# A change to a kernel

A Trainium2 kernel in raw Bass. Each change is traced through the code before it is run; then its result is given, and at the end why.

## The inputs

From the reference program:

~~~python
D_MODEL = 1024
BATCH = 1
SEQ = 1024
DEPTH = 2
N_MEM = 256
EPS = 1e-6
CHUNK = 64
CONV_W = 4
GLA_HEADS = 4
GLA_DK = 64
GLA_DV = 128
GLA_KEY = GLA_HEADS * GLA_DK
GLA_VAL = GLA_HEADS * GLA_DV
GLA_GATE_RANK = 16
GLA_GATE_NORM = 16.0
LRU_WIDTH = D_MODEL // 2
LRU_BLOCKS = 4
LRU_BLOCK = LRU_WIDTH // LRU_BLOCKS
LRU_C = 8.0
AB_IN = 2 * GLA_KEY + 2 * GLA_VAL + GLA_GATE_RANK + 2 * LRU_WIDTH
AB_MIX = GLA_VAL + LRU_WIDTH
GDN_HEADS = 8
GDN_DK = 128
GDN_DV = 128
GDN_KEY = GDN_HEADS * GDN_DK
GDN_VAL = GDN_HEADS * GDN_DV
GDN_CONV_CH = 2 * GDN_KEY + GDN_VAL
GDN_IN = GDN_CONV_CH + GDN_VAL + 2 * GDN_HEADS
XA_HEADS = 4
XA_DH = D_MODEL // XA_HEADS
D_FF = 4 * D_MODEL
N_EVEN = (DEPTH + 1) // 2
N_ODD = DEPTH // 2
kernel_name = "hybrid_gla_rglru_gdn_memxattn_block"
F32 = jnp.float32
~~~

The reference program's inputs, by name, type and shape:

~~~text
x: float32 [1, 1024, 1024]
mem: float32 [1, 256, 1024]
mix_pre_g: float32 [2, 1024]
mix_post_g: float32 [2, 1024]
ab_w_in: float32 [1, 1024, 2576]
gla_gk_w2: float32 [1, 16, 256]
gla_gk_b: float32 [1, 256]
gla_norm_g: float32 [1, 128]
lru_conv_w: float32 [1, 4, 512]
lru_conv_b: float32 [1, 512]
lru_w_a: float32 [1, 4, 128, 128]
lru_b_a: float32 [1, 512]
lru_w_x: float32 [1, 4, 128, 128]
lru_b_x: float32 [1, 512]
lru_lambda: float32 [1, 512]
ab_w_out: float32 [1, 1024, 1024]
gdn_w_in: float32 [1, 1024, 4112]
gdn_conv_w: float32 [1, 4, 3072]
gdn_a_log: float32 [1, 8]
gdn_dt_bias: float32 [1, 8]
gdn_norm_g: float32 [1, 128]
gdn_w_out: float32 [1, 1024, 1024]
xa_pre_g: float32 [2, 1024]
xa_mem_g: float32 [2, 1024]
xa_post_g: float32 [2, 1024]
xa_w_q: float32 [2, 1024, 1024]
xa_w_kv: float32 [2, 1024, 2048]
xa_w_o: float32 [2, 1024, 1024]
mlp_pre_g: float32 [2, 1024]
mlp_post_g: float32 [2, 1024]
mlp_w1: float32 [2, 1024, 4096]
mlp_w2: float32 [2, 4096, 1024]
~~~

## The kernel

This version passes the check below. Parts that the changes do not touch are left out, as marked.

~~~python
from contextlib import ExitStack
import concourse.bass as bass
from concourse import mybir
F32 = mybir.dt.float32
F32R = mybir.dt.float32r
U8 = mybir.dt.uint8
ALU = mybir.AluOpType
ACT = mybir.ActivationFunctionType
AX_X = mybir.AxisListType.X
ds = bass.ds
P = 128
D = 1024
SEQ = 1024
KT = D // P
HALF = 512
# ... lines 16 to 18 left out
LEVELS = 7
# ... lines 20 to 24 left out
GDN_H = 8
# ... lines 26 to 34 left out
class Steps:
    AHEAD = 2
    def __init__(self, sem, names):
        self.sem, self.names, self.next = sem, names.split(), 0
    def credit(self, eng):
        self.eng = eng
        eng.sem_inc(self.sem, self.AHEAD * len(self.names))
    def at(self, name, i=0):
        return (i + self.AHEAD) * len(self.names) + (self.names.index(name) + 1)
    def done(self, ins, name, i=None):
        assert self.names[self.next] == name, (self.names[self.next], name)
        self.next = (self.next + 1) % len(self.names)
        ins.then_inc(self.sem, 1)
        if i is not None:
            self.eng.wait_ge(self.sem, self.at(name, i))
class Chain:
    def __init__(self, eng, sem):
        self.eng, self.sem, self.base, self.k = eng, sem, 0, 0
# ... lines 53 to 66 left out
        self.slot, self.prev, self.nth, self.after, self.lag = [], [], [], [], []
        self.at, self.by_hand = {}, set()
        self.ring, self.last, self.held, self.count = 0, {}, {}, {}
    def unit(self, width=1):
        if width == 2:
            self.ring += self.ring % 2
        banks = tuple((self.ring + k) % 4 for k in range(width))
        self.ring += width
        self.need.append(max(self.last.get(b, -1) for b in banks))
        for b in banks:
            self.last[b] = len(self.banks)
        self.banks.append(banks)
        return len(self.banks) - 1
# ... lines 80 to 95 left out
        plan.at[name] = (len(plan.slot), len(plan.banks))
# ... lines 97 to 133 left out
def build(nc, xT, memT, wstream, lru_w, gk_w2, pvec_in, consts_in, masks_in, outT):
# ... lines 135 to 137 left out
    with ExitStack() as ctx:
        def place(name, offset, shape, dt):
            return nc.alloc_sbuf_tensor_at(name, shape, dt, offset=base + offset)
        def sem(name):
            return ctx.enter_context(nc.semaphore(name))
# ... lines 143 to 152 left out
        masks = place("masks", 124416, [P, 2 * LEVELS + 2, P], U8)
        pvec = place("pvec", 126464, [P, N_COL + 2], F32)
        small = place("small", 127520, [P, 320], F32)
        sq = place("sq", 128800, [P, HALF], F32)
        work = place("work", WORK, [P, 20, SEQ], F32)
        hid = place("hid", WORK + 8 * UNIT, [P, MLP_T, 2, SEQ], F32R)
        hidf = place("hidf", WORK + 8 * UNIT, [P, MLP_T, 2, SEQ], F32)
        memhl = place("memhl", WORK + 12 * UNIT, [P, 2, KT * N_MEM], F32R)
        ps = ctx.enter_context(nc.psum_tensor("ps", [P, 8, HALF], F32))
# ... lines 162 to 168 stand in the diff
            return flat(work[:, t:t + n, :])
        def heads(t, n=GDN_H):
            return unit(t)[:, 0:n * P].rearrange("p (h n) -> p h n", h=n)
# ... lines 172 to 177 left out
        def bank(b, n=1):
            return flat(ps[:, b:b + n, :])
        def out_of(u):
            return bank(plan.banks[u][0], len(plan.banks[u]))
        E = [slice(e * HALF, (e + 1) * HALF) for e in range(2)]
# ... lines 183 to 190 left out
        def over(ap, n):
            return ap.unsqueeze(2).to_broadcast([P, ap.shape[1], n])
        def every(ap, n):
            return ap.unsqueeze(1).to_broadcast([P, n, ap.shape[1]])
# ... lines 195 to 203 left out
        act_chain, dve_chain = sem("act_chain"), sem("dve_chain")
# ... lines 205 to 222 left out
        gprep = Steps(sem("gla_prep"), "sub")
        gpool = Steps(sem("gla_pool"), "E")
        gsel = Steps(sem("gla_select"), "m0 L0 m1 L1 m2 L2 m3 L3 S")
        gexp = Steps(sem("gla_exp"), "exp stage")
        gev = Steps(sem("gla_evac"), "tr o")
        gpe = Steps(sem("gla_pe"), "tr L0 L1 L2 L3 o s")
# ... lines 229 to 234 left out
            sem("ba_t"), sem("ba_copy"), sem("ba_sig"), sem("ba_x"), sem("ba_exp"), sem("ba_g"), sem("ba_cum"),
            sem("ba_done"))
        inv = range(LEVELS - 1)
# ... lines 238 to 248 stand in the diff
        HEADS = [(0, 0), (1, 0), (0, 1), (1, 1), (2, 0), (3, 0), (2, 1), (3, 1)]
        READY = {"mix0": 0, "out0": KT, "xq0": 2 * KT, "xo0": 4 * KT, "mlp0": 5 * KT, "mix1": 7 * KT, "xq1": 9 * KT,
# ... lines 251 to 265 left out
        gla = {
# ... lines 267 to 275 left out
            "decay": [small[:, 308 + 2 * j:310 + 2 * j].unsqueeze(2) for j in range(2)],
        }
        gs = {name: small[:, 128 + 8 * k:128 + 8 * k + n] for name, k, n in
              (("rkq", 0, 16), ("dec", 2, 8), ("gd", 3, 8), ("egl", 4, 8), ("gl", 5, 8), ("egt", 6, 8), ("g", 7, 8),
               ("ro", 8, 8), ("oss", 9, 8), ("nb", 10, 8), ("bt", 11, 8), ("beg", 12, 8), ("rqs", 13, 8), ("egs", 14, 8))}
        def halves(ap, level):
            half = CH >> (level + 1)
            v = ap.rearrange("p h (n s t) -> p h n s t", s=2, t=half)
            return v[:, :, :, 0, :], v[:, :, :, 1, :]
# ... lines 285 to 290 stand in the diff
            half = CH >> (lv + 1)
            return ap.rearrange("p h (n s t) -> p h n s t", s=2, t=half)[:, :, :, 1, :]
        def gdn_chunks(link, prepare, finish, both, per):
# ... lines 294 to 340 left out
        def _(pool):
            def gla_prepare(c, j):
# ... lines 343 to 345 left out
                for level in range(LEVELS):
                    b_lo, b_up = halves(b, level)
                    e_lo, e_up = halves(e[:, level], level)
                    ref = b_lo[:, :, :, b_lo.shape[3] - 1:b_lo.shape[3]].to_broadcast(list(b_lo.shape))
                    tt(e_lo, ref, b_lo, ALU.subtract)
                    tt(e_up, b_up, ref, ALU.subtract)
                gprep.done(tt(e[:, 7], b[:, :, CH - 1:CH].to_broadcast([P, 2, CH]), b, ALU.subtract), "sub")
# ... lines 353 to 356 left out
                for level in range(LEVELS):
# ... lines 358 to 361 left out
            def gdn(p):
                pool.wait_ge(pact.sem, pact.at("L", p))
                ppool.done(nc.gpsimd.tensor_tensor(heads(5), heads(5), over(gs["nb"], CH), ALU.mult), "L")
                pool.wait_ge(fpe.sem, fpe.at("su", p - 1))
                ppool.done(nc.gpsimd.tensor_tensor(unit(18), unit(4), unit(0), ALU.mult), "qg")
                pool.wait_ge(pact.sem, pact.at("sc", p))
                pool.wait_ge(pdve.sem, pdve.at("kn", p))
                ppool.done(nc.gpsimd.tensor_tensor(heads(17), heads(7), over(gs["dec"], P), ALU.mult), "kd")
# ... lines 370 to 384 left out
        def _(eng):
# ... lines 386 to 388 left out
            def met():
                eng.sem_inc(act_waits, 1)
            def split_hi(n, arrived=0):
# ... lines 392 to 395 left out
                A(whi[s][:], wraw[s][:], ACT.Copy).then_inc(w_hi, 1)
# ... lines 397 to 421 left out
            def epilogue(u, t, e):
# ... lines 423 to 425 left out
                A(uh(t, e), out_of(u), ACT.Copy).then_inc(evac, 1)
            def hi(b, t, e, gain, k0):
                eng.wait_ge(h_new, 16 * b + 8 * e + t + 1)
                A(ph(t, 0, e), hh(t, e), ACT.Copy, scale=col(gain, k0 + t)).then_inc(hi_ready, 1)
# ... lines 430 to 466 left out
            def mem_norm_end(layer):
                eng.wait_ge(mem_stat, layer + 1)
                link(A(small[:, 0:N_MEM], bank(7)[:, 0:N_MEM], ACT.Ln, scale=1.0 / D, bias=eps_col))
                A(small[:, 0:N_MEM], small[:, 0:N_MEM], ACT.Exp, scale=-0.5).then_inc(mem_rstd, 1)
                eng.wait_ge(mem_n, layer + 1)
                A(memhl[:, 0, :], unit(8, 2), ACT.Copy).then_inc(mem_hi, 1)
            def first_parts():
                for t in range(KT):
                    eng.wait_ge(x_tile_in[t], 16)
                    A(part(t, 0), tile(hres, t), ACT.Copy, scale=col("mix_pre_g", t)).then_inc(hi_ready, 1)
                    first_square(tile(hres, t), t)
            def mixer_out(layer):
# ... lines 479 to 489 left out
                for k in range(2 * KT):
                    splits(u + k)
                    eng.wait_ge(unit_done, u + k + 1)
                    A(kv[:, k, :], out_of(u + k)[:, 0:N_MEM], ACT.Copy).then_inc(evac, 1)
# ... lines 494 to 504 left out
            def attention(layer):
# ... lines 506 to 516 left out
                def transposed(i):
                    eng.wait_ge(xa_t, k8 + i + 1)
                    A(pt, bank(6, 2), ACT.Copy).then_inc(xa_pt, 1)
                def result(i):
# ... lines 521 to 523 left out
                    A(act[:, 2 * h:2 * h + 2, 0, E[e]], work[:, 2 * h:2 * h + 2, E[e]], ACT.Copy).then_inc(hi_ready, 1)
# ... lines 525 to 561 left out
            def hidden(u, k, h0, g=0, per=0):
# ... lines 563 to 565 left out
                A(hid[:, t, 0, E[e]], hidf[:, t, 1, E[e]], ACT.Copy).then_inc(hid_hi, 1)
# ... lines 567 to 613 left out
            def mixer0():
# ... lines 615 to 642 left out
                for t in range(LRU_T):
                    eng.wait_ge(lru_in, t + 1)
                    A(unit(t), R(t), ACT.Exp, scale=small[:, 300 + t:301 + t])
                    A(R(t), R(t), ACT.Tanh, scale=small[:, 304 + t:305 + t]).then_inc(lru_decay, 1)
# ... lines 647 to 653 left out
                for t in range(GLA_H):
                    splits(ub + 4 + t)
                    eng.wait_ge(evac, ub + 4 + t + 1)
# ... lines 657 to 662 stand in the diff
                    eng.wait_ge(gpe.sem, gpe.at("L3", c - 2))
                    eng.wait_ge(gprep.sem, gprep.at("sub", c))
                    eng.wait_ge(gsel.sem, gsel.at("S", c - 2))
# ... lines 666 to 670 left out
                    met()
                    A(vs, work[:, 8:12, ds(c * CH, CH)], ACT.Copy)
                    A(gla["QS"][j], work[:, 4:6, ds(c * CH, CH)], ACT.Copy)
                    gexp.done(A(ks, work[:, 6:8, ds(c * CH, CH)], ACT.Copy), "stage", c)
                def finish(c, j):
                    eng.wait_ge(gpe.sem, gpe.at("tr", c))
                    A(gla["ktok"], bank(5)[:, 0:2 * P].rearrange("p (h n) -> p h n", h=2), ACT.Copy)
                    gev.done(A(gla["vtok"], bank(4).rearrange("p (h n) -> p h n", h=4), ACT.Copy), "tr", c)
                    eng.wait_ge(gpe.sem, gpe.at("o", c))
                    met()
                    gev.done(A(work[:, 8:12, ds(c * CH, CH)], bank(6).rearrange("p (h n) -> p h n", h=4), ACT.Copy),
# ... lines 682 to 685 left out
                eng.wait_ge(gsel.sem, gsel.at("S", NCH - 1))
# ... lines 687 to 697 left out
                for h in range(GLA_H):
                    eng.wait_ge(o_n, h + 1)
                    A(part(LRU_T + h, 0), unit(8 + h), ACT.Copy).then_inc(hi_ready, 1)
                split_hi(plan.at["out0"][0] + 3)
                eng.wait_ge(act_ready, 2 * KT)
            def mixer1():
# ... lines 704 to 739 left out
                beta = small[:, 64:128].rearrange("p (c h) -> p c h", c=NCH)
                ba = unit(9)[:, 0:128].rearrange("p (c k) -> p c k", c=NCH)
                A(beta, ba[:, :, 0:GDN_H], ACT.Sigmoid).then_inc(ba_sig, 1)
# ... lines 743 to 748 left out
                link.loop(GDN_H - 3, 0, lambda i: body(2, i))
                count["split"] += 4 * (GDN_H - 4)
                body(7)
                def in_dram(kind):
                    done = 16 + 32 * GDN_H
                    eng.wait_ge(stored[kind in (1, 2)], done - 16 if kind in (0, 1) else done)
                def load(kind, c):
                    eng.dma_start(heads(kind), qkvz[kind, :, :, ds(c * CH, CH)].rearrange("h p n -> p h n")) \
                        .then_inc(loaded[kind], 16)
                def loads(p):
                    eng.wait_ge(pdve.sem, pdve.at("at", p - 1))
# ... lines 760 to 762 left out
                def squares(p):
                    eng.wait_ge(ppe.sem, ppe.at(f"x{LEVELS - 2}1", p - 1))
                    eng.wait_ge(pdve.sem, pdve.at("dg", p))
                    eng.wait_ge(loaded[1], 16 * p + 16)
                    pact.done(A(unit(7), unit(1), ACT.Square), "sqk", p)
                    eng.wait_ge(loaded[0], 16 * p + 16)
                    pact.done(A(unit(14), unit(0), ACT.Square), "sqq", p)
                    eng.wait_ge(ppe.sem, ppe.at("nrm", p))
                    link(A(gs["rkq"], bank(4)[:, 0:16], ACT.Ln, bias=eps_col))
                    pact.done(A(gs["rkq"], gs["rkq"], ACT.Exp, scale=-0.5), "rk", p)
                def new_values(c):
                    eng.wait_ge(fpe.sem, fpe.at("vn", c))
                    fact.done(A(unit(16), bank(6, 2), ACT.Copy), "vn", c)
                def decays(p):
                    eng.wait_ge(pdve.sem, pdve.at("m", p))
                    pact.done(A(unit(4), bank(0, 2), ACT.Exp), "eg", p)
                    pact.done(A(unit(5), unit(5), ACT.Exp), "L", p)
                    pact.done(A(unit(6), unit(6), ACT.Exp, scale=-1.0), "LT", p)
                    A(gs["dec"], gs["gd"], ACT.Exp)
                    A(gs["egl"], gs["gl"], ACT.Exp)
                    pact.done(A(gs["egt"], gs["g"], ACT.Exp), "sc", p)
                    eng.wait_ge(ppe.sem, ppe.at("knt", p))
                    pact.done(A(unit(8), bank(2, 2), ACT.Copy), "knt", p)
                def output_squares(c):
                    eng.wait_ge(fdve.sem, fdve.at("o1", c))
                    eng.wait_ge(fpe.sem, fpe.at("su", c))
                    fact.done(A(unit(16), unit(19), ACT.Square), "osq", c)
                def output_rms(c):
# ... lines 791 to 799 stand in the diff
                        ms = slice(2 * g, 2 * g + 2)
                        eng.wait_ge(ppe.sem, ppe.at(f"q{n}{g}", p))
                        if last:
                            copy = A(Qt[:, ms, :], bank(2 * g)[:, 128 * g:128 * g + 128]
                                     .rearrange("p (m n) -> p m n", m=2), ACT.Copy)
                        else:
                            copy = A(Qc[:, :, ms, :], ps[:, 2 * g:2 * g + 2, 64 * g:64 * g + 64]
                                     .rearrange("p t (m n) -> p t m n", m=2), ACT.Copy)
                        pact.done(copy, f"q{n}{g}", p)
                        eng.wait_ge(ppe.sem, ppe.at(f"t{n}{g}", p))
                        pact.done(A(Xc[:, ms, :], bank(4 + g)[:, 256 * g:256 * g + 256]
                                    .rearrange("p (m n) -> p m n", m=2), ACT.Copy), f"t{n}{g}", p)
                    if last:
                        for r, at in T64:
                            copy = A(heads(13)[r, :, at], Zc[r], ACT.Copy)
                        pact.done(copy, "zd", p)
                def result_hi(c):
                    eng.wait_ge(fdve.sem, fdve.at("res", c))
                    met()
                    fact.done(A(act[:, :, 0, ds(c * CH, CH)], heads(19), ACT.Copy), "hi", c)
                def prepare(p):
                    for kind in (1, 0, 2):
                        in_dram(kind)
# ... lines 823 to 829 stand in the diff
                            loads(p + 1)
                    in_dram(3)
                def both(c, more):
                    load(3, c)
                    squares(c + 1)
# ... lines 835 to 841 stand in the diff
                            output_rms(c)
                            if more:
                                loads(c + 2)
# ... lines 845 to 849 left out
                def finish(c):
                    load(3, c)
                    new_values(c)
                    output_squares(c)
# ... lines 854 to 859 stand in the diff
            for t in range(KT):
                eng.dma_start(hres[:, t, :], xT[:, t, :]).then_inc(x_tile_in[t], 16)
            eng.dma_start(unit(10), lru_w).then_inc(lruw_in, 16)
            eng.dma_start(small[0:16, 0:256], gk_w2).then_inc(lruw_in, 16)
            eng.dma_start(unit(14, 2), masks_in.rearrange("p m n -> p (m n)")).then_inc(mask_in, 16)
            eng.wait_ge(const_in, 32)
            eng.wait_ge(cols_set, 2)
# ... lines 867 to 872 stand in the diff
            mixer0()
            for layer in range(2):
                if layer:
# ... lines 876 to 880 left out
        def _(eng):
            V = nc.vector
            TT, TS, STT = V.tensor_tensor, V.tensor_scalar, V.scalar_tensor_tensor
            link = Chain(eng, dve_chain)
            count = {"sq": 0, "adds": 0, "normed": 0, "split": 0}
            def met():
                eng.sem_inc(dve_waits, 1)
# ... lines 888 to 935 left out
            def first_lo():
                link(V.memset(unit(SSQ), 0.0))
# ... lines 938 to 956 left out
            def log1p(e, out, s, s2):
                link(TS(s, e, 2.0, None, ALU.add))
                link(V.reciprocal(s, s))
# ... lines 960 to 1023 left out
            def attention(layer):
# ... lines 1025 to 1047 left out
                def output(i):
                    h, e = HEADS[i]
                    eng.wait_ge(xa_v, k8 + i + 1)
                    V.tensor_copy(work[:, 2 * h:2 * h + 2, E[e]], ps[:, 6:8, :]).then_inc(xa_o, 1)
# ... lines 1052 to 1119 left out
            def mlp(layer):
# ... lines 1121 to 1132 left out
                def total(u, k, g=0, per=0, first=False):
                    t, e = k % 8, k // 8
                    eng.wait_ge(unit_done, per * g + (u + 8 + k + 1))
                    if first:
                        V.tensor_copy(uh(t, e), out_of(u + 8 + k)).then_inc(evac, 1)
# ... lines 1138 to 1207 left out
            def decay_rates():
# ... lines 1209 to 1214 left out
                TS(small[:, 304:308], small[:, 288:292], LRU_C, None, ALU.mult).then_inc(lru_lam, 1)
            def mixer0():
# ... lines 1217 to 1238 left out
                def gla_gate(hp):
# ... lines 1240 to 1245 left out
                    def scan(c):
                        b = gk[:, ds(c * CH, CH)]
                        V.tensor_tensor_scan(b, ones, b, 0.0, ALU.mult, ALU.add).then_inc(gk_cum, 1)
# ... lines 1249 to 1283 left out
                def finish(c, j):
# ... lines 1285 to 1291 left out
                    for pair in range(4):
                        eng.wait_ge(gpe.sem, gpe.at(f"L{pair}", c))
                        met()
                        for lv in range(2):
                            mask = masks[:, 2 * pair + lv, :].unsqueeze(1).unsqueeze(1).to_broadcast([P, 2, 2, CH])
                            data = ps[:, 2 * (pair % 2):2 * (pair % 2) + 2, lv * W2:(lv + 1) * W2] \
                                .rearrange("p a (b n) -> p a b n", b=2)
                            gsel.done(V.copy_predicated(at4, mask, data), f"L{pair}" if lv else f"m{pair}", c)
                            if not lv:
                                met()
                    eng.wait_ge(gpe.sem, gpe.at("s", c))
                    eng.wait_ge(gsel.sem, gsel.at("S", c - 1))
# ... lines 1304 to 1311 left out
                for t in range(LRU_T):
                    V.tensor_copy(part(t, 0), unit(t)).then_inc(hi_ready, 1)
# ... lines 1314 to 1326 left out
            def mixer1():
# ... lines 1328 to 1373 left out
                V.tensor_copy(grid(0, 16), heads_of(bank(4, 2))[:, :, 0:16]).then_inc(ba_copy, 1)
                eng.wait_ge(ba_copy, 1)
                dt = pvec[:, COL["gdn_dt_bias"]:COL["gdn_dt_bias"] + 8]
                TT(grid(128), grid(0, 16)[:, :, 8:16], every(dt, NCH), ALU.add).then_inc(ba_x, 1)
# ... lines 1378 to 1382 left out
                link(TT(grid(320), grid(320), every(grids[:, 256:264], NCH), ALU.mult))
                TS(grids[:, 512:576], grids[:, 320:384], -1.0, None, ALU.mult).then_inc(ba_g, 1)
                link.loop(GDN_H - 3, 9, lambda i: body(2, i))
                count["split"] += 4 * (GDN_H - 4)
                body(7)
                eng.wait_ge(silu_done, 3 * GDN_H + 3)
                eng.wait_ge(ba_cum, 1)
# ... lines 1390 to 1401 stand in the diff
                    V.tensor_copy(gs["egs"], gs["egl"])
                    TS(gs["rqs"], gs["rkq"][:, 8:16], float(P) ** -0.5, None, ALU.mult)
                    V.tensor_copy(gs["g"], small[:, ds(p * GDN_H, GDN_H)])
                    link(V.tensor_copy(gs["bt"], small[:, ds(p * GDN_H + 64, GDN_H)]))
                    TS(gs["nb"], gs["bt"], -1.0, None, ALU.mult)
                    pdve.done(TT(g, every(ident, GDN_H), over(gs["g"], CH), ALU.mult), "dg", p)
                def rhs(c):
                    on_pe(fpe, "ks", c)
                    link(TT(heads(19), heads_of(bank(6, 2)), over(gs["beg"], P), ALU.mult))
                    fdve.done(TT(unit(9), unit(9), unit(19), ALU.subtract), "r", c)
                def differences(p):
                    on_pe(ppe, "grow", p)
                    grow = heads_of(bank(0, 2))
                    V.tensor_copy(gs["gl"], grow[:, :, CH - 1:CH].rearrange("p h o -> p (h o)"))
# ... lines 1416 to 1418 left out
                    pdve.done(TS(unit(6), unit(4), 0.0, None, ALU.max), "m", p)
                def keys(p):
                    on_pe(ppe, "kt", p)
                    on_act(pact, "rk", p)
                    pdve.done(TT(heads(7), heads_of(bank(2, 2)), over(gs["rkq"][:, 0:8], P), ALU.mult), "kn", p)
                def values_(p):
                    on_pe(ppe, "vt", p)
                    pdve.done(TT(heads(9), heads_of(bank(4, 2)), over(gs["bt"], P), ALU.mult), "vb", p)
                def output_state(c, su_bank=0):
                    on_pe(fpe, "o", c)
                    fdve.done(TT(heads(19), heads_of(bank(6, 2)), over(gs["rqs"], P), ALU.mult), "o1", c)
                    link(TT(S, S, over(gs["egs"], P), ALU.mult))
# ... lines 1431 to 1439 stand in the diff
                    link(TT(LT, LT, every(masks[:, CAUSAL, :], GDN_H), ALU.mult))
                def output_squares(c):
                    on_act(fact, "osq", c)
                    fdve.done(V.tensor_reduce(gs["oss"], heads(16), AX_X, ALU.add), "ss", c)
                def matrix(p):
                    on_pool(ppool, "L", p)
# ... lines 1446 to 1455 stand in the diff
                def output_scaled(c):
                    on_act(fact, "ro", c)
                    fdve.done(TT(heads(19), heads(19), over(gs["ro"], P), ALU.mult), "o2", c)
                def level(p, n):
                    lv = LEVELS - 2 - n
                    w = 32 if lv else 64
                    for k in range(2):
                        on_pe(ppe, f"x{n}{k}", p)
                        met()
                        for o in range(2):
                            hs = slice(4 * k + o, 4 * k + 4, 2)
                            data = bank(2 * k + o)[:, 2 * w * k:2 * w * k + 2 * w]
                            if lv:
                                new = upper(Zc[:, hs, :], lv)
                                at = (lv - 1) % 2 * 64
                                mask = upper(masks[:, COMPACT + (lv - 1) // 2, at:at + 64].unsqueeze(1), lv) \
                                    .to_broadcast(list(new.shape))
                                copy = V.copy_predicated(new, mask, data.rearrange("p (m n t) -> p m n t", m=2,
                                                                                   t=new.shape[3]))
                            else:
                                copy = V.tensor_copy(Z[0:64, hs, 64:P],
                                                     data[0:64].rearrange("p (m n) -> p m n", m=2))
                        pdve.done(copy, f"z{n}{k}")
                def result(c, ot_bank=6):
                    on_pe(fpe, "ot", c)
# ... lines 1481 to 1483 left out
                def result_lo(c):
                    on_act(fact, "hi", c)
                    fdve.done(TT(act[:, :, 1, ds(c * CH, CH)], heads(19), act[:, :, 0, ds(c * CH, CH)].bitcast(F32),
                                 ALU.subtract), "lo", c)
                def prepare(p):
                    start(p)
                    identity(p)
                    differences(p)
# ... lines 1492 to 1497 stand in the diff
                        level(p, n)
                def both(c, more):
                    p = c + 1
# ... lines 1501 to 1503 left out
                    differences(p)
                    keys(p)
                    values_(p)
# ... lines 1507 to 1512 stand in the diff
                        level(p, n)
                        if n == 0:
                            output_scaled(c)
# ... lines 1516 to 1522 left out
                def finish(c):
                    link(V.tensor_copy(gs["egs"], gs["egl"]))
# ... lines 1525 to 1532 left out
                for name in ("egl", "rkq"):
                    link(V.memset(gs[name], 0.0))
                gdn_chunks(link, prepare, finish, both, 6)
            for s in (gsel, pdve, fdve):
# ... lines 1537 to 1542 left out
            link(V.tensor_copy(masks[:], unit(14, 2).rearrange("p (m n) -> p m n", n=P)))
# ... lines 1544 to 1552 left out
        def _(eng):
            mm, tr = nc.tensor.matmul, nc.tensor.transpose
            link = Chain(eng, None)
            def met():
                eng.sem_inc(pe_waits, 1)
# ... lines 1558 to 1563 left out
            def units(pairs, e, rhs=of_act, kts=KT, first=0, width=HALF, ready=None, after=None, i=0, di=0):
                for kt in range(kts):
                    if ready:
                        eng.wait_ge(*ready(kt))
                    for n, u in pairs:
# ... lines 1569 to 1573 left out
                        for hl, xp in ((0, 0), (0, 1), (1, 0)):
                            last = mm(out_of(u)[:, 0:width], (wlo if hl else whi)[s][:, at:at + P], rhs(kt, xp, e),
# ... lines 1576 to 1580 left out
            def both_halves(n, u, i=0):
# ... lines 1582 to 1585 left out
                for kt in range(KT):
                    for hl, xp in ((0, 0), (0, 1), (1, 0)):
                        for e in range(2):
                            last = mm(out_of(u)[:, E[e]], (wlo if hl else whi)[s][:, kt * P:(kt + 1) * P],
                                      act[:, kt, xp, E[e]], start=kt == hl == xp == 0, stop=kt == KT - 1 and hl == 1)
                last.then_inc(unit_done, 1)
            def first_pair(n, u):
                eng.wait_ge(w_split, n + 2)
                for kt in range(KT):
                    eng.wait_ge(act_ready, kt + 1)
                    for j in range(2):
                        for hl, xp in ((0, 0), (0, 1), (1, 0)):
                            for e in range(2):
                                last = mm(out_of(u + j)[:, E[e]],
# ... lines 1600 to 1604 left out
            def first_stat():
                eng.wait_ge(first_used, KT)
                for e in range(2):
                    last = mm(bank(4 + e), ones, uh(SSQ, e), start=True, stop=True)
                last.then_inc(stat_done, 1)
            def stat(b, which):
                e = int(which in (POST_B, PRE_B))
                eng.wait_ge(sq_used, added(b, which))
                mm(bank(4 + e), ones, uh(SSQ, e), start=True, stop=True).then_inc(stat_done, 1)
            def mem_stat_(layer):
                eng.wait_ge(mem_ssq, layer + 1)
                mm(bank(7)[:, 0:N_MEM], ones, small[:, 0:N_MEM], start=True, stop=True).then_inc(mem_stat, 1)
# ... lines 1617 to 1761 left out
            def mixer0():
# ... lines 1763 to 1768 left out
                for t in range(LRU_T):
                    eng.wait_ge(lru_conv, t + 1)
                    for k in range(2):
# ... lines 1772 to 1774 left out
                        for half in range(2):
                            at = slice(half * HALF, (half + 1) * HALF)
                            last = mm(out_of(u)[:, at], w, unit(t)[:, at], start=True, stop=True)
                        last.then_inc(unit_done, 1)
                for hp in range(2):
                    u = ua + 9 + 2 * LRU_T + hp
                    eng.wait_ge(evac, plan.need[u] + 1)
                    for half in range(2):
                        at = slice(half * HALF, (half + 1) * HALF)
                        last = mm(out_of(u)[:, at], small[0:16, hp * P:(hp + 1) * P], unit(11)[0:16, at], start=True,
# ... lines 1785 to 1789 left out
                def chunk(c, j):
# ... lines 1791 to 1796 left out
                    for pair in range(4):
                        if pair < 2:
                            eng.wait_ge(gsel.sem, gsel.at(f"L{pair + 2}", c - 1))
                        else:
                            eng.wait_ge(gsel.sem, gsel.at(f"L{pair - 2}", c))
                        for lv in range(2):
                            level = 2 * pair + lv
                            for h in range(GLA_H):
                                par, hp = h % 2, h // 2
                                rows = slice(64 * par, 64 * par + 64)
                                lhs = e[rows, level, hp, :] if level < DIAG else ks[rows, hp, :]
                                rhs = e[rows, level, hp, :] if level < DIAG else q[rows, hp, :]
                                at = lv * W2 + hp * CH
                                last = mm(ps[:, 2 * (pair % 2) + par, at:at + CH], lhs, rhs, start=True, stop=True)
                        gpe.done(last, f"L{pair}")
                    eng.wait_ge(gev.sem, gev.at("tr", c))
                    eng.wait_ge(gsel.sem, gsel.at("S", c - 1))
                    eng.wait_ge(gsel.sem, gsel.at("L3", c))
                    for h in range(GLA_H):
                        par, hp = h % 2, h // 2
                        o = bank(6)[:, h * CH:(h + 1) * CH]
                        mm(o, gla["S"][:, hp, :], gla["QZ"][j][:, h, :], start=True, stop=False)
                        last = mm(o, gla["vtok"][:, h, :], gla["AT"][:, 2 * par + hp, :], start=False, stop=True)
                    gpe.done(last, "o")
                    for h in range(GLA_H):
                        par, hp = h % 2, h // 2
                        last = mm(ps[64 * par:64 * par + 64, 7, hp * P:(hp + 1) * P],
# ... lines 1824 to 1830 left out
                eng.wait_ge(gsel.sem, gsel.at("S", NCH - 1))
                for h in range(GLA_H):
# ... lines 1833 to 1835 left out
                    for half in range(2):
                        at = slice(half * HALF, (half + 1) * HALF)
                        last = mm(bank(4 + 2 * (h % 2), 2)[:, at], ones, unit(4 + h)[:, at], start=True, stop=True)
                    last.then_inc(o_stat, 1)
            def mixer1():
# ... lines 1841 to 1845 left out
                transposes(heads_of(bank(4, 2)), heads(7), NCH).then_inc(ba_t, 1)
# ... lines 1847 to 1849 left out
                mm(bank(6)[:, 0:64], tri, unit(9)[:, 512:576], start=True, stop=True).then_inc(ba_cum, 1)
# ... lines 1851 to 1853 left out
                link.loop(GDN_H - 3, 0, head)
                def on(steps, name, i):
                    eng.wait_ge(steps.sem, steps.at(name, i))
                def each(first_bank, lhs, rhs, hs=range(GDN_H), start=True, stop=True):
                    for h in hs:
                        last = mm(bank(first_bank + (h // 4 - hs[0] // 4))[:, (h % 4) * P:(h % 4 + 1) * P],
# ... lines 1860 to 1866 stand in the diff
                        last = mm(bank(k), ones, unit(4)[:, k * HALF:(k + 1) * HALF], start=True, stop=True)
                    ppe.done(last, "grow")
                    eng.wait_ge(loaded[1], 16 * p + 16)
                    ppe.done(transposes(heads_of(bank(2, 2)), heads(1), GDN_H), "kt")
                    on(pact, "sqq", p)
                    for k, t in enumerate((7, 14)):
                        for h in range(GDN_H):
                            last = mm(bank(4)[:, 8 * k + h:8 * k + h + 1], heads(t)[:, h, :], ones[:, 0:1], start=True,
                                      stop=True)
                    ppe.done(last, "nrm")
                def state_keys(c):
                    on(fdve, "s", c - 1)
                    on(pdve, f"z{LEVELS - 2}1", c)
                    fpe.done(each(6, KNT, S), "ks")
                def new_values(c):
                    on(fdve, "r", c)
                    on(pact, "zd", c)
                    fpe.done(each(6, Z, R), "vn")
                def keys_values(p):
                    on(pdve, "kn", p)
                    ppe.done(transposes(heads_of(bank(2, 2)), KN, GDN_H), "knt")
                    eng.wait_ge(loaded[2], 16 * p + 16)
                    on(pact, "rk", p)
                    ppe.done(transposes(heads_of(bank(4, 2)), heads(2), GDN_H), "vt")
                def output_state(c, su_bank=0):
                    on(fact, "vn", c)
                    on(ppool, "kd", c)
                    for h in range(GDN_H):
                        o = bank(6 + h // 4)[:, (h % 4) * P:(h % 4 + 1) * P]
                        mm(o, QG[:, h, :], S[:, h, :], start=True, stop=False)
                        last = mm(o, AT[:, h, :], VN[:, h, :], start=False, stop=True)
                    fpe.done(last, "o")
                    if not su_bank:
                        on(pact, "eg", c + 1)
                    fpe.done(each(su_bank, KD, VN), "su")
                def matrices(p, c):
                    on(pact, "knt", p)
                    if c is not None:
                        on(fdve, "o1", c)
# ... lines 1906 to 1916 stand in the diff
                    fpe.done(transposes(heads_of(bank(ot_bank, 2)), heads(19), GDN_H), "ot")
                def products(n, k):
                    lv = LEVELS - 2 - n
                    for m in (2 * k, 2 * k + 1):
                        for t, (r, at) in enumerate(T64):
                            for o, (ro, _) in enumerate(T64):
                                if lv:
                                    last = mm(bank(2 * k + t)[ro, 32 * m:32 * m + 32], M[r, 2 * m + o, at],
                                              upper(Zc[r, 2 * m + o:2 * m + o + 1, :], lv)[:, 0], start=True, stop=True)
                                elif t:
                                    last = mm(bank(2 * k)[ro, 64 * m:64 * m + 64], M[r, 2 * m + o, 0:64], Zc[r, 2 * m + o, :],
                                              start=True, stop=True)
                    return last
                def updates(n, k):
                    lv = LEVELS - 2 - n
                    for m in (2 * k, 2 * k + 1):
                        for t, (r, at) in enumerate(T64):
                            for o, (ro, _) in enumerate(T64):
                                if lv:
                                    last = mm(bank(2 * k + o)[r, 32 * m:32 * m + 32], Xc[ro, m, at], Qc[ro, t, m, :],
                                              start=True, stop=True)
                                elif not t:
                                    last = mm(bank(2 * k + o)[r, 64 * m:64 * m + 64], Xc[ro, m, at], Qt[ro, m, :],
                                              start=True, stop=True)
                    return last
                def inverse(p, between=None):
                    for n in inv:
                        if n == 2 and between:
                            between()
                        for k in range(2):
# ... lines 1947 to 1953 stand in the diff
                                on(pdve, "at", p)
                            for m in (2 * k, 2 * k + 1):
                                last = tr(bank(4 + k)[:, P * m:P * m + P], flat(Zc[:, 2 * m:2 * m + 2, :]), ident)
                            ppe.done(last, f"t{n}{k}")
                        for k in range(2):
                            on(pact, f"t{n}{k}", p)
                            met()
                            ppe.done(updates(n, k), f"x{n}{k}")
# ... lines 1962 to 1989 left out
            for s in (gpe, ppe, fpe):
# ... lines 1991 to 1999 left out
def host_arrays(x):
# ... lines 2001 to 2014 left out
    for layer in range(2):
        if layer:
            w = x["gdn_w_in"][0]
            for h in range(GDN_H):
                if h == 1:
                    stream += blocks(w[:, 4 * GDN_H * P:])
                for kind in range(4):
                    at = kind * GDN_H * P + h * P
# ... lines 2023 to 2041 left out
    for level in range(LEVELS):
# ... lines 2043 to 2045 left out
    own = 64 * (tok[:, None] // 64) + np.arange(64)[None, :]
    compact = [np.take_along_axis(m, own, 1) for m in levels[1:]]
    compact = [np.concatenate(compact[k:k + 2], axis=1) for k in range(0, 6, 2)]
    compact += [np.zeros((P, P), bool)] * (LEVELS - 1 - len(compact))
    masks = np.stack(levels + [np.eye(P, dtype=bool)] + compact + [levels[-1].T, tok[:, None] <= tok[None, :]], axis=1)
# ... lines 2051 to 2068 left out
~~~

## The check

Each version is built for the chip and then run in the instruction-level simulator with its race detector on. The run must end, and the outputs must be finite and agree with the reference within bounds. A version can fail by a data race, a semaphore race, a deadlock, NaN or inf, wrong values, a read of memory that it has not written, or a refusal by the build. The simulator fills memory that was never written with NaN and refuses most reads of bytes that still belong to an earlier tile.

## Change 1, to the kernel above

~~~diff
--- before.py
+++ after.py
@@ -162,7 +162,7 @@
         qkvz = nc.dram_tensor("qkvz", [4, GDN_H, P, SEQ], F32, kind="Internal").ap()
         ident, ones, tri = consts[:, 0:P], consts[:, P:2 * P], consts[:, 2 * P:3 * P]
         one_col, eps_col = pvec[:, N_COL:N_COL + 1], pvec[:, N_COL + 1:N_COL + 2]
-        DIAG, COMPACT, PAIRS, CAUSAL = LEVELS, LEVELS + 1, 2 * LEVELS, 2 * LEVELS + 1
+        DIAG, COMPACT, CAUSAL = LEVELS, LEVELS + 1, 2 * LEVELS + 1
         def flat(ap):
             return ap.rearrange("p a n -> p (a n)")
         def unit(t, n=1):
@@ -238,11 +238,11 @@
         ppe = Steps(sem("gdn_prep_pe"), "grow kt nrm knt vt g qk z " +
                     " ".join(f"q{n}0 t{n}0 q{n}1 t{n}1 x{n}0 x{n}1" for n in inv))
         fpe = Steps(sem("gdn_fin_pe"), "ks vn o su ot")
-        pact = Steps(sem("gdn_prep_act"), "sqk sqq rk eg L LT sc knt z " +
+        pact = Steps(sem("gdn_prep_act"), "sqk sqq rk eg L LT sc knt " +
                      " ".join(f"q{n}0 t{n}0 q{n}1 t{n}1" for n in inv) + " zd")
         fact = Steps(sem("gdn_fin_act"), "vn osq ro hi")
         ppool = Steps(sem("gdn_prep_pool"), "L qg kd")
-        pdve = Steps(sem("gdn_prep_dve"), "dg m kn vb mn x0 beg at " +
+        pdve = Steps(sem("gdn_prep_dve"), "dg m kn vb mn z beg at " +
                      " ".join(f"z{n}{k}" for n in inv for k in range(2)))
         fdve = Steps(sem("gdn_fin_dve"), "r o1 s ss o2 res lo")
         out_done = sem("out_done")
@@ -285,6 +285,7 @@
         T64 = [(slice(64 * t, 64 * t + 64), slice(64 * t, 64 * t + 64)) for t in range(2)]
         Xc = unit(12)[:, 0:HALF].rearrange("p (m n) -> p m n", m=GDN_H // 2)
         Zc = unit(12)[:, HALF:SEQ].rearrange("p (h n) -> p h n", h=GDN_H)
+        own = small[:, 248:312]
         Qc = unit(14)[:, 0:256].rearrange("p (t m n) -> p t m n", t=2, m=GDN_H // 2)
         Qt = unit(14)[:, 0:256].rearrange("p (m n) -> p m n", m=GDN_H // 2)
         def upper(ap, lv):
@@ -657,6 +658,7 @@
                     A(unit(12 + t), unit(12 + t), ACT.Silu).then_inc(gate_ready, 1)
                 splits(ub + 8)
                 splits(ub + 9)
+                nc.scalar.preload_act_table_set("natural_log_exp_and_others")
                 eng.wait_ge(lru_y, LRU_T)
                 def prepare(c, j):
                     e, vs, ks = gla["E"][j], gla["VS"][j], gla["KS"][j]
@@ -791,9 +793,6 @@
                     eng.wait_ge(fdve.sem, fdve.at("ss", c))
                     link(A(gs["ro"], gs["oss"], ACT.Ln, scale=1.0 / P, bias=eps_col))
                     fact.done(A(gs["ro"], gs["ro"], ACT.Exp, scale=-0.5), "ro", c)
-                def first_z(p):
-                    eng.wait_ge(ppe.sem, ppe.at("z", p))
-                    pact.done(A(Zc, bank(0).rearrange("p (h n) -> p h n", h=GDN_H), ACT.Copy), "z", p)
                 def level(p, n):
                     last = n == LEVELS - 2
                     for g in range(2):
@@ -823,7 +822,6 @@
                         load(kind, p)
                     squares(p)
                     decays(p)
-                    first_z(p)
                     for n in inv:
                         level(p, n)
                         if n == 0:
@@ -835,7 +833,6 @@
                     new_values(c)
                     decays(c + 1)
                     output_squares(c)
-                    first_z(c + 1)
                     for n in inv:
                         level(c + 1, n)
                         if n == 0:
@@ -854,6 +851,7 @@
                     output_rms(c)
                     result_hi(c)
                     split_hi(plan.at["out1"][0] + 3)
+                nc.scalar.preload_act_table_set("natural_log_exp_and_others")
                 gdn_chunks(link, prepare, finish, both, 2)
             for s in (gexp, gev, pact, fact):
                 s.credit(eng)
@@ -867,6 +865,7 @@
             for n in range(3):
                 split_hi(n)
             first_parts()
+            nc.scalar.preload_act_table_set("natural_log_exp_and_others")
             link(A(small[:, 284:288], pvec[:, COL["lru_lambda"]:COL["lru_lambda"] + 4], ACT.Abs))
             A(small[:, 284:288], small[:, 284:288], ACT.Exp, scale=-1.0).then_inc(lam_exp, 1)
             first_rstd()
@@ -1390,12 +1389,14 @@
                 link(V.tensor_copy(small[:, 0:64], bank(6)[:, 0:64]))
                 link(V.memset(unit(15), 0.0))
                 link(V.memset(unit(13), 0.0))
+                for r, at in T64:
+                    copy = V.tensor_copy(own[r], ident[r, at])
+                link(copy)
                 eng.wait_ge(ba_sig, 2)
                 def on_pe(steps, name, i):
                     eng.wait_ge(steps.sem, steps.at(name, i))
                 on_act = on_pool = on_pe
                 g, L, LT, S = heads(4), heads(5), heads(6), heads(15)
-                Y = unit(12)[:, 0:HALF].rearrange("p (h n) -> p h n", h=GDN_H)
                 Z = heads(13)
                 def start(p):
                     on_pool(ppool, "kd", p - 1)
@@ -1431,9 +1432,7 @@
                     on_pe(fpe, "su", c)
                     fdve.done(TT(unit(15), unit(15), bank(su_bank, 2), ALU.add), "s", c)
                 def identity(p):
-                    for r, at in T64:
-                        copy = V.tensor_copy(Y[r], ident[r, at].unsqueeze(1).to_broadcast([64, GDN_H, 64]))
-                    link(copy)
+                    link(V.tensor_copy(Zc, every(own, GDN_H)))
                 def decayed(p):
                     on_act(pact, "sc", p)
                     pdve.done(TT(gs["beg"], gs["bt"], gs["egt"], ALU.mult), "beg", p)
@@ -1446,10 +1445,12 @@
                     on_pe(ppe, "g", p)
                     pdve.done(TT(unit(10), bank(6, 2), unit(5), ALU.mult), "mn", p)
                     met()
-                    for r, at in T64:
-                        pairs = masks[r, PAIRS, at].unsqueeze(1).to_broadcast([64, GDN_H, 64])
-                        copy = V.copy_predicated(Y[r], pairs, heads(10)[r, :, at])
-                    pdve.done(copy, "x0", p)
+                def seed(p):
+                    on_pe(ppe, "z", p)
+                    at = (LEVELS - 2) % 2 * 64
+                    pairs = masks[:, COMPACT + (LEVELS - 2) // 2, at:at + 64]
+                    pdve.done(V.copy_predicated(Zc, every(pairs, GDN_H),
+                                                bank(0).rearrange("p (h n) -> p h n", h=GDN_H)), "z", p)
                 def scores(p):
                     on_pe(ppe, "qk", p)
                     pdve.done(TT(unit(11), bank(4, 2), unit(6), ALU.mult), "at", p)
@@ -1492,6 +1493,7 @@
                     keys(p)
                     values_(p)
                     matrix(p)
+                    seed(p)
                     decayed(p)
                     scores(p)
                     for n in inv:
@@ -1507,6 +1509,7 @@
                     output_state(c)
                     matrix(p)
                     output_squares(c)
+                    seed(p)
                     decayed(p)
                     scores(p)
                     for n in inv:
@@ -1860,7 +1863,6 @@
                                   lhs[:, h, :], rhs[:, h, :], start=start, stop=stop)
                     return last
                 KN, KNT, R, M, AT, Z, S, VN, KD, QG = (heads(t) for t in (7, 8, 9, 10, 11, 13, 15, 16, 17, 18))
-                Y = unit(12)[:, 0:HALF].rearrange("p (h n) -> p h n", h=GDN_H)
                 def start(p):
                     on(pdve, "dg", p)
                     for k in range(2):
@@ -1906,11 +1908,11 @@
                     ppe.done(each(6, KNT, KNT), "g")
                     on(pdve, "vb", p)
                     ppe.done(each(4, KNT, heads(0)), "qk")
-                    on(pdve, "x0", p)
+                    on(pdve, "mn", p)
                     met()
                     for h in range(GDN_H):
                         for r, at in T64:
-                            last = mm(bank(0)[r, 64 * h:64 * h + 64], Y[r, h, :], ident[r, at], start=True, stop=True)
+                            last = mm(bank(0)[r, 64 * h:64 * h + 64], M[r, h, at], ident[r, at], start=True, stop=True)
                     ppe.done(last, "z")
                 def output_transposes(c, ot_bank=6):
                     on(fdve, "o2", c)
@@ -1947,7 +1949,7 @@
                             if n:
                                 on(pdve, f"z{n - 1}{k}", p)
                             elif k == 0:
-                                on(pact, "z", p)
+                                on(pdve, "z", p)
                             met()
                             ppe.done(products(n, k), f"q{n}{k}")
                             if n == 0 and k == 0:
~~~

### Trace

1. The diff, in order.
- `PAIRS` goes as a name; the host mask array keeps 16 planes.
- `pact` loses `z`; in `pdve`, `x0` becomes `z`.
- `own = small[:, 248:312]` is new.
- Three `preload_act_table_set` calls are added on ScalarE.
- ScalarE `first_z` (bank 0 to `Zc`) and both its calls go.
- VectorE fills `own` once from `ident`.
- `identity(p)` now writes `Zc` instead of `Y`.
- `matrix` keeps only `mn`; new `seed(p)` merges bank 0 into `Zc` and signals `z`.
- TensorE's `z` product waits for `mn` and reads `M`; `products(0, 0)` waits for `pdve` `z`.

2. Does `own` fit and stay free? `small` has 320 columns. The last `gs` entry, `egs`, is at 128 + 8*14 = 240 to 247, so 248 to 311 is clear of `gs`. Mixer0 uses 284 to 311 for lambda, LRU scales and decay, before mixer1. The memory norm uses 0 to 255 and would hit 248 to 255, but it would equally hit `gs` at 128 to 247 while the chunks run. The first and second 64 rows are written from `ident[0:64, 0:64]` and `ident[64:128, 64:128]`, then `link(copy)` follows. Every row is written before `identity(0)`. Closed.

3. Is the arithmetic the same? Formerly `Y = I + pairs*M`, with `PAIRS = levels[-1].T`, was transposed blockwise. Now `M[r, h, at]` times `ident` gives the transposed block, and the mask must be `levels[6]` untransposed. `(LEVELS - 2) % 2 * 64` = 5 % 2 * 64 = 64, and the plane is `COMPACT + 2`. The host list `levels[1:]` puts level 6 at index 5, in the second half of compact plane 2. It matches. The diagonal comes from `own`. Shapes are `[P, 8, 64]` for output, mask and data. Values close.

4. Are the operands legal? `seed` has VectorE reading PSUM and a U8 SBUF mask and writing fp32 SBUF, the same kinds as the existing GLA `copy_predicated`. The PE product has K = 64 and M = 64, output on the same 64-row half, 512 columns in bank 0. `identity` is an SBUF copy from a broadcast. Nothing is refused here.

5. Do the step names follow their order? `pdve` in `prepare`: `dg`, `m`, `kn`, `vb`, `mn`, `z`, `beg`, `at`, then `z00` onward. The calls run matrix, seed, decayed, scores. In `both`, `output_squares(c)` signals `fdve` only. `pact` goes from `knt` to `q00`. ScalarE's `level` waits on PE `q00`, which waits on `pdve` `z`. PE `z` waits for `mn`, which VectorE issues before `seed`. No cycle appears.

6. Is bank 0 protected? In `both`, state update `su(c)` uses banks 0 and 1; VectorE reads them for `s`, before `matrix(p)`. PE writes `z` after `mn`, hence after that read. ScalarE's `eg` read precedes `L`, then Pool `L`, then `mn`. After `seed`, `products(0, 0)` writes bank 0 only after `on(pdve, "z", p)`. Products for k = 1 are later on PE. Closed.

7. Do PE reads of `Zc` for chunk p see the seed? The wait on `z` covers both `identity` and `seed`, which run in order on VectorE with a link after the first. The transposes follow those products on PE. Closed.

8. Who still reads `Zc` of chunk p-1 when `identity(p)` writes it? PE readers are the transposes and products of level 5; VectorE waits for `x51` in `level(p-1, 5)`, so these are finished. ScalarE also reads: after `t51` it runs `copy = A(heads(13)[r, :, at], Zc[r], ACT.Copy)` twice and signals `zd`. PE `x51` waits only for `pact` `t51`, not `zd`. So `z51` on VectorE does not imply `zd`.

9. Does a wait between `z51(c)` and `identity(c + 1)` supply it? `start(p)` holds `on_pool(ppool, "kd", p - 1)`, from long before, then small copies and `dg`; no `pact` wait. In `both`, three unprinted lines precede `differences(p)`. `start(p)` and `rhs(c)` both must stand before the later steps, and `identity(p)` is needed before `seed`; these plausibly fill the three lines. `rhs(c)` waits for `ks`, whose PE code waits for `s(c-1)` and `z51(c)`, neither implying `zd(c)`.

10. Could `ks(c)` carry it indirectly? PE `start(p)` waits for `pact` `sqq` of p, which ScalarE issues after `zd(c)`. If PE runs `start(p)` before `state_keys(c)`, and VectorE runs `rhs(c)` before `identity(p)`, the order exists. Both orders lie in unprinted lines. In the printed `prepare`, `identity` directly follows `start`; with that order in `both`, no wait helps.

11. Was this covered before? Old `identity` wrote `Y`, the first half of unit 12, whose last reader was PE `x51`. The old first writer of `Zc` was ScalarE's own `first_z`, behind ScalarE's own wait for `zd` in `pact.done(copy, "zd", p)`. The rewrite moved that writer to VectorE and added no wait on `zd`. With c = 0: `zd(0)` reads columns 512 to 1023 of unit 12 while `identity(1)` may write the same bytes. The same holds at c = 7 and at the last pair.

12. Remaining: the preloads touch no data; the ScalarE page says a load is placed before an activation that needs one, so tables later switched are still served. The `z` product reading `M` instead of `Y` meets no late writer, since the next `mn` comes after `x51`.

13. Masks, steps and bank 0 hold. The open fault is `Zc`: VectorE's write for the next chunk against ScalarE's `zd` read, ordered by no printed wait and closed only by a favourable unprinted order on both PE and VectorE. The forecast is a data race on unit 12, with a pass as the alternative.

Verdict before the run: it fails with a data race (chance of passing: 42 in 100).

### Result

The version failed with a data race.

~~~text
RaceCondition: Single-core race (core 0)
WRITE(work_69) without proper synchronization with prior op READ(work_69) which is Activation instruction #821, but this WRITE is only synchronized with Activation instructions through #820.
Prior Instruction I-2621 : ACT Activation wait:S[gdn_prep_act]>=98 out=[dt.float32@work_69_set+13312:[[20480, 64], [128, 8], [1, 64]]] in=[dt.float32@work_69_set+12800:[[20480, 64], [1, 512]], 0, 1, 0] func=ActivationFunctionType.Copy 
Current Instruction I-6000 : DVE TensorCopy wait:S[gdn_prep_dve]>=R[DVE_tmp_5997] out=[dt.float32@work_69_set+12800:[[20480, 128], [1, 512]]] in=[dt.float32@small_67_set+248:[[320, 128], [0, 8], [1, 64]]]  update:S[dve_chain]++1
~~~

## Trying a fix

Step 8 found it: I-2621, Activation #821, reads `Zc` at 12800 for `zd`, while VectorE's I-6000 rewrites it from `own` in `identity`, synchronized only through #820. The writer must wait for `zd` of chunk `p - 1`; inside `identity` one wait serves both callers.

~~~diff
--- before.py
+++ after.py
@@ -1433,4 +1433,5 @@
                     fdve.done(TT(unit(15), unit(15), bank(su_bank, 2), ALU.add), "s", c)
                 def identity(p):
+                    on_act(pact, "zd", p - 1)
                     link(V.tensor_copy(Zc, every(own, GDN_H)))
                 def decayed(p):
~~~

The signal sits on the second `zd` copy, behind #821 in ScalarE's queue. For p = 0 the target is twice the number of names, exactly the credit. ScalarE issues `zd(c)` before its part of `both(c)`, and it needs nothing of chunk c + 1, so no cycle appears. The remaining risk is a second fault in later chunks, in bank 0 or in unprinted lines; the printed orders there hold, so a pass is likely. Chance of passing: 90 in 100.

The patched version passed the check.

The pass confirms that the wait on `zd` closes the race in the simulator and brings no deadlock there; the patched version was not run on a chip. It cures the fault and keeps the whole change. What it gives up is only the overlap of the `zd` copies with `identity`, which was the fault. That `identity` has a second caller, in `both`, rests on left-out lines.

## Why change 1 failed

The rule comes from the message: a write must be ordered after an earlier read of the same bytes, and a wait on `t51` does not cover a copy that ScalarE issues after it.

In the passing kernel ScalarE's `first_z` was the first writer of `Zc` for the next chunk. It stood behind `pact.done(copy, "zd", p)`, which waits for `zd` on that same engine.

A chip is exposed too: the Trainium skill's overview says engines run in parallel and unsynchronised access to the same memory is a real hazard. A late read would put the bare identity in the diagonal blocks of `Z`. No run shows how often the timing would allow it.

The trace in hindsight. The forecast was right. Step 8 decided it, and step 11 correctly names the old writer.

One claim in step 11 is false: "The same holds at c = 7". Eight chunks give p from 0 to 7, and no `identity(8)` exists; the last pair is c = 6 with p = 7.

Steps 9 and 10 rested on left-out lines of `both` and on a guess at the order of `start`, `rhs` and `identity`. The result settles that doubt: no unprinted wait supplied the edge before the write. The patched version passed with that one edge added.

To carry over. When a buffer's first writer for the next chunk moves to another engine, list every reader of the old contents, including copies issued after the last signal the new writer's wait chain reaches, and find a wait that covers each.
